# A change to a kernel

A Trainium2 kernel in raw Bass. Each change is traced through the code before it is run; then its result is given, and at the end why.

## The inputs

From the reference program:

~~~python
D_MODEL = 1024
BATCH = 1
SEQ = 256
DEPTH = 2
POOL_WINDOWS = (2, 4, 8, 16)
POOL_GROUP = 128
POOL_WIDTH = POOL_GROUP * len(POOL_WINDOWS)
ATTN_HEADS = 8
HEAD_DIM = 64
ATTN_WIDTH = ATTN_HEADS * HEAD_DIM
MOBA_BLOCK = 256
MOBA_TOPK = 3
Q_CHUNK = 64
RNN_BLOCKS = 10
RNN_BLOCK = 128
RNN_WIDTH = RNN_BLOCKS * RNN_BLOCK
RNN_CONV = 4
RG_C = 8.0
D_FF = 2816
FFN_CONV = 3
EPS = 1e-6
NEG_INF = -1e30
N_EVEN = (DEPTH + 1) // 2
N_ODD = DEPTH // 2
PLE_DIM = 256
Q_BLOCK = 128
MLA_HEADS = 8
MLA_Q_RANK = 256
MLA_KV_RANK = 128
MLA_NOPE = 64
MLA_ROPE = 32
MLA_V = 64
ROPE_THETA = 10000.0
DIFF_HEADS = 4
DIFF_QK = 64
DIFF_V = 128
WIN_HEADS = 8
WIN_KV_HEADS = 2
WIN_GROUP = WIN_HEADS // WIN_KV_HEADS
WIN_HEAD_DIM = 64
WINDOW = 128
N_ALIBI = DIFF_HEADS + WIN_HEADS
N_BRANCH = 3
BRANCH_WIDTH = 512
CONV_WIDTH = 3
IN_COLS = sum(IN_SPLITS)
_drawn_inputs = setup_inputs
def setup_inputs(seed=0):
    out = dict(first_inputs(seed))
    for name, value in second_inputs(seed + 1).items():
        if name != "x":
            out[name + "_2"] = value
    return out
def setup_inputs(seed=0):
    import zlib
    import numpy as np
    out = dict(_drawn_inputs(seed))
    spreads = {}
    factors = {'pa_q_gain': 4.505,
     'pa_k_gain': 4.939,
     'rg_b_a': 8.0,
     'rg_b_x': 8.0,
     'ffn_conv_b': 3.988,
     'g_q_lora_2': 8.0,
     'g_kv_lora_2': 8.0,
     'g_mla_q_2': 8.0,
     'g_mla_k_2': 8.0,
     'g_diff_q_2': 3.311,
     'g_diff_k_2': 3.445,
     'lam_q1_2': 9.197,
     'lam_q2_2': 8.0,
     'lam_k2_2': 5.05,
     'g_diff_out_2': 3.131,
     'g_win_q_2': 8.0,
     'g_win_k_2': 8.0,
     'conv_b_2': 5.702,
     'g_ple_2': 2.692,
     'g_ple_in_2': 7.198}
    for name, (base, spread) in spreads.items():
        noise = np.random.default_rng([zlib.crc32(name.encode()), seed]).standard_normal(out[name].shape)
        drawn = base * np.exp(spread * noise) if base else spread * noise
        out[name] = jnp.asarray(drawn.astype(out[name].dtype))
    for name, factor in factors.items():
        out[name] = (out[name] * factor).astype(out[name].dtype)
    return out
~~~

## The kernel

This version passes the check below. Parts that the changes do not touch are left out, as marked.

~~~python
from contextlib import ExitStack
import concourse.bass as bass
from concourse import mybir
ALU = mybir.AluOpType
ACT = mybir.ActivationFunctionType
AX = mybir.AxisListType
F32 = mybir.dt.float32
F32R = mybir.dt.float32r
I32 = mybir.dt.int32
P = 128
S = 256
D = 1024
# ... lines 13 to 30 left out
RG_ORDER = ("g0", "x0", "g1", "x1", "g2", "x2", "g3", "o0", "x3", "o1", "x4", "g4", "o2", "o3", "o4")
RG_STORED = ("g0", "x0", "g1", "x1", "o0", "g2", "x2", "o1", "g3", "x3", "o2", "g4", "x4", "o3", "o4")
RG_FILL = ("g1", "g2", "g3", "o1", "g4")
# ... lines 34 to 37 left out
def unit_bases():
    at, out = 0, {}
    for st in STAGES:
        out[st] = at
        at += UNITS[kind(st)]
    return out, at
CONSTS = [("ident", P), ("ones", P), ("perm", P), ("pick", 32), ("rpick", 32), ("kpick", 16), ("spread", 8 * P),
# ... lines 45 to 52 left out
def columns(table):
    at, out = 0, {}
    for name, w in table:
        out[name] = (at, w)
        at += w
    return out, at
def build(nc, W, XT, CON, CON0, VEC, PW, RW, PE_T, POSR, POSC, LAM, OUT, stages=STAGES):
# ... lines 60 to 63 left out
    with ExitStack() as ctx:
# ... lines 65 to 88 left out
        qk = sb("qk", [P, 25, S])
# ... lines 90 to 125 left out
        names = """con_in gain_in vec_in pos_in pa_in pool_in rg_in pe_in out_done
# ... lines 127 to 135 left out
            rgelu rtx xcv rmm rsig rth rm rsb rgy ryhi ry_ready
# ... lines 137 to 139 left out
        sems = {n: sem(n) for n in names}
# ... lines 141 to 159 left out
        B = {s: base[s] - first for s in used}
# ... lines 161 to 291 left out
        def _(sp):
# ... lines 293 to 303 left out
            at, of = con_at["spread"][0], con_from["spread"][0]
            rat, rof = con_at["rspread"][0], con_from["rspread"][0]
            for n in range(NRAW, N_UNITS):
                sp.wait_ge(sems["lo_done"], n - NRAW + 1)
                sp.dma_start(raw[:, n % NRAW], W[stored(n)]).then_inc(raw_in[n % NRAW], 16)
                if n == NRAW:
                    for g in range(4):
                        rows = slice(32 * g, 32 * g + 32)
                        sp.dma_start(con[rows, at:at + 2 * P], CON[0:32, of:of + 2 * P]).then_inc(sems["spread_in"], 16)
# ... lines 313 to 331 left out
        def _(act):
# ... lines 333 to 339 left out
            def after(n, i=None):
                if i is None:
                    while state["split"] <= min(n + 3, N_UNITS - 1):
                        split(state["split"])
                        state["split"] += 1
                else:
                    split(n + 3, i)
# ... lines 347 to 515 left out
                if p >= 2:
                    act.wait_ge(sems["w_used"], ub + 25 + p - 1)
                    after(ub + 25 + p - 2)
                nc.scalar.activation(y_hi[:, p % 2].rearrange("p a n -> p (a n)"), ot_tiles(s, p), ACT.Copy)\
                    .then_inc(sems["bhi"], 1)
            def attention(s, fillers):
                n = PLAN[kind(s)]["maps"]
                for i in range(n + 1):
                    if kind(s) == "hy" and i == n - 2:
                        branch_input(s, 0)
                        branch_input(s, 1)
                    early = i % 2 == 1 and i < n and not att_maps(s)[i]["dist"]
                    if early:
                        softmax(s, i)
                    if i:
                        for u in uses(s, i - 1):
                            turn(s, u)
                    if i < n and not early:
                        softmax(s, i)
                    if i in fillers:
                        after(fillers[i])
                    if kind(s) == "hy" and i == 9:
                        act.wait_ge(sems["od_ss"], hys.index(s) + 1)
                        nc.scalar.activation(odr[:], odss[:], ACT.Sqrt, bias=eps, scale=1.0 / 128)\
                            .then_inc(sems["od_root"], 1)
                for u in uses(s, n):
                    turn(s, u)
            def to_h(s, src, j):
                nc.scalar.activation(pair(h_hi, j), pair(src, j), ACT.Copy).then_inc(sems["h2hi"], 1)
            def pa(s):
                ub = B[s]
                norm(s)
                for e in range(4):
                    after(ub + e)
                    evacuate(s, e, pair(qk, e), set_slot(s, e))
                set_root(s, 0, 64, 4)
                for e in (4, 5):
                    after(ub + e)
                    token_values(s, e, 512 * (e - 4)).then_inc(sems["in_ev"], 1)
                attention(s, {1: ub + 6, 3: ub + 7})
                act.wait_ge(sems["vec_in"], 16)
                for j in range(2):
                    act.wait_ge(sems["pm_done"], j + 1)
                    for t in range(2):
                        last = nc.scalar.activation(hf[:, 2 * j + t], bank[j][:, t * S:(t + 1) * S], ACT.Copy,
                                                    scale=v_("pool_scale", 2 * j + t))
                    last.then_inc(sems["psc"], 1)
                    act.wait_ge(sems["psc"], j + 1)
                    to_h(s, hf, j)
                for p in range(2):
                    act.wait_ge(sems["pt_ev"], use_no(s, ("pair", p)) + 1)
                    to_h(s, hf, 2 + p)
                for n in range(8, 11):
                    after(ub + n)
            def rg_constants():
                link(nc.scalar.activation(rgt[:, 0], lamr, ACT.Abs))
                nc.scalar.activation(rgt[:, 1], rgt[:, 0], ACT.Exp, scale=-1.0).then_inc(sems["rgc_act"], 1)
                act.wait_ge(sems["rgc_act"], 1)
                nc.scalar.activation(rgt[:, 2], rgt[:, 1], ACT.Ln, bias=1.0).then_inc(sems["rgc_act"], 1)
            def rg(s):
                norm(s)
                c0 = scaled_before(s)
                at = lambda u: B[s] + RG_ORDER.index(u)
                def scaled(u):
                    act.wait_ge(sems["scaled"], c0 + RG_SCALED.index(u) + 1)
                def gelu(k):
                    scaled(f"g{k}")
                    g = pair(qk, (1, 11)[k % 2])
                    nc.scalar.activation(g, g, ACT.Gelu_apprx_tanh).then_inc(sems["rgelu"], 1)
                def branch(k):
                    scaled(f"x{k}")
                    for t in range(2):
                        last = nc.scalar.activation(qk[:, t], bank[5][:, t * S:(t + 1) * S], ACT.Identity,
                                                    bias=v_("rgv", 16 * k + 8 * t + 4), scale=v_("rgv", 16 * k + 8 * t + 3))
                    last.then_inc(sems["rtx"], 1)
                after(at("g0"))
                gelu(0)
                branch(0)
                after(at("x0"))
                act.wait_ge(sems["rgc_ready"], 1)
# ... lines 596 to 601 stand in the diff
                    for t in range(2):
                        last = nc.scalar.activation(qk[:, 6 + t], bank[7][:, t * S:(t + 1) * S], ACT.Tanh, bias=hb(t, 6),
# ... lines 604 to 622 stand in the diff
                    else:
                        gelu(k)
                        after(at("o3"))
            def hy(s):
                L, ub, c = hys.index(s), B[s], s[-1]
                norm(s)
                after(ub)
                evacuate(s, 0, ot[:, 0], pair(sq, 0))
                after(ub + 1)
                evacuate(s, 1, ot[:, 1], pair(sq, 1))
                for e in (2, 3, 4, 5):
                    after(ub + e)
                    if e == 2:
                        act.wait_ge(sems["cst_done"], 2 * L + 2)
                        for j, (dim, w) in enumerate(((256, 0), (128, 1))):
                            nc.scalar.activation(crs[:, j], bank[6][:, j * S:(j + 1) * S], ACT.Sqrt, bias=eps,
                                                 scale=1.0 / dim).then_inc(sems["crms"], 1)
                    evacuate(s, e, pair(qk, e - 2), set_slot(s, e - 2))
                act.wait_ge(sems["cf_done"], L + 1)
                nc.scalar.activation(y_hi[:, 0].rearrange("p a n -> p (a n)"), ot[:, 0], ACT.Copy)
                nc.scalar.activation(y_hi[:, 1, 0], ot[:, 1, 0:S], ACT.Copy).then_inc(sems["chi"], 1)
                sqs = lambda k: set_slot(s, k)
                after(ub + 6)
                evacuate(s, 6, qk[:, 8:10].rearrange("p a n -> p (a n)"), sqs(4))
                set_root(s, 0, 64, 4)
                evacuate(s, 7, qk[:, 13:15].rearrange("p a n -> p (a n)"), sqs(5))
                evacuate(s, 8, qk[:, 15:17].rearrange("p a n -> p (a n)"), sqs(6))
                after(ub + 7)
                evacuate(s, 9, qk[:, 17:19].rearrange("p a n -> p (a n)"), sqs(7))
                evacuate(s, 10, qk[:, 19:21].rearrange("p a n -> p (a n)"), sqs(8))
                evacuate(s, 11, qk[:, 21:23].rearrange("p a n -> p (a n)"), sqs(9))
                krs = sqs(10)
                nc.scalar.activation(krs[:, 0:S], cq[:, 3], ACT.Square).then_inc(sems["krsq"], 1)
                evacuate(s, 12, val[:, 1024:1536])
                evacuate(s, 13, val[:, 1536:2048])
                after(ub + 8)
                set_root(s, 1, 96, 11)
                after(ub + 9)
                evacuate(s, 14, qk[:, 10:12].rearrange("p a n -> p (a n)"), sqs(11))
                after(ub + 10)
                act.wait_ge(sems["scaled"], scale_no(s, 15))
                token_values(s, 15, 2048, S, 128)
                b = bank[(total(s, "groups") + 15) % 2]
                nc.scalar.activation(qk[:, 12], b[:, 0:S], ACT.Copy)
                nc.scalar.activation(sqs(12)[:, 0:S], b[:, 0:S], ACT.Square).then_inc(sems["in_ev"], 1)
                after(ub + 11)
                token_values(s, 16, 0).then_inc(sems["in_ev"], 1)
                set_root(s, 2, 64, 13)
                token_values(s, 17, 512).then_inc(sems["in_ev"], 1)
                after(ub + 12)
                attention(s, {2 * j + 1: ub + 13 + j for j in range(12)})
                act.dma_start(val[:, 0:512], PE_T[int(c)]).then_inc(sems["pe_in"], 16)
                act.wait_ge(sems["in_ev"], total(s, "groups") + 30)
                for b in range(3):
                    g = wide[:, 8 * b:8 * b + 8].rearrange("p a n -> p (a n)")
                    nc.scalar.activation(g, g, ACT.Sigmoid).then_inc(sems["sig_done"], 1)
                    if b:
                        branch_input(s, b + 1)
                branch_input(s, 4)
                branch_input(s, 5)
                after(ub + 29)
                for j in range(4):
                    act.wait_ge(sems["mg_up"], 4 * L + j + 1)
                    to_h(s, sq, j)
                after(ub + 30)
                act.wait_ge(sems["pe_in"], 16 * (L + 1))
                nc.scalar.activation(y_hi[:, 1].rearrange("p a n -> p (a n)"), val[:, 0:512], ACT.Copy).then_inc(sems["pehi"], 1)
                for n in range(31, 34):
                    after(ub + n)
            def ple(s):
                L, ub = ples.index(s), B[s]
                norm(s)
                after(ub + 1)
                i = used.index(s) + 1
                for b in range(4):
                    act.wait_ge(sems["scaled"], scaled_before(s) + b + 1)
                    nc.scalar.activation(pair(wide, 8 + b), bank[b][:], ACT.Sigmoid).then_inc(sems["ple_ev"], 1)
                    if i < len(used):
                        if b == 2:
                            act.wait_ge(sems["w_used"], ub + 4)
# ... lines 703 to 727 left out
        def _(dve):
# ... lines 729 to 735 left out
            def after(n, i=None):
                if i is None:
                    while state["split"] <= min(n + 3, N_UNITS - 1):
                        split(state["split"])
                        state["split"] += 1
                else:
                    split(n + 3, i)
# ... lines 743 to 805 left out
            def ffn(s):
# ... lines 807 to 810 left out
                def conv(t, tap, sh, s0, i):
                    o = vec_at[cols][0] + 4 * (nt * s0 + t) + tap
                    w = vec[:, o:o + 1] if i is None else vec[:, bass.ds(i * (8 * nt) + o, 1)]
                    z = ff_banks(s0)[t // 2]
                    a = (t % 2) * S
                    dst = T[:, t, max(sh, 0):S + min(sh, 0)]
                    src = z[:, a + max(-sh, 0):a + S - max(sh, 0)]
                    return V.scalar_tensor_tensor(out=dst, in0=src, scalar=w, in1=dst, op0=ALU.mult, op1=ALU.add)
                taps = ((1, 1), (0, 2)) if causal else ((0, 1), (2, -1))
                def step(s0, i=None):
# ... lines 821 to 830 left out
                    conv(0, *taps[0], s0, i)
                    link(conv(1, *taps[0], s0, i))
                    conv(0, *taps[1], s0, i)
                    conv(1, *taps[1], s0, i).then_inc(sems["cvu" if causal else "cvg"], 1)
# ... lines 835 to 840 left out
                    if causal:
                        dve.wait_ge(sems["tg"], cdone(1))
                        conv(2, *taps[0], s0, i)
                        link(conv(3, *taps[0], s0, i))
                        conv(2, *taps[1], s0, i)
                        conv(3, *taps[1], s0, i).then_inc(sems["cvg"], 1)
# ... lines 847 to 1017 left out
                    scale_group(s, e)
                    after(ub + e)
                dve.wait_ge(sems["vec_in"], 16)
                for name, w, dim in [("pa_gain", 4, 64)] + [(f"{n}{L}", w, dim) for L in range(2) for n, w, dim in (
                        ("g_diff", 4, 64), ("g_win", 4, 64), ("g_mla", 6, 96))]:
                    last = V.tensor_scalar(v_(name, 0, w), v_(name, 0, w), dim ** -0.5, None, ALU.mult)
                link(last)
                set_scale(s, 0)
                for k in range(4):
                    head_norm(s, k, (2 * k, 2 * k + 1), (v_("pa_gain", 2 * k), v_("pa_gain", 2 * k + 1)))
                after(ub + 5)
                dve.wait_ge(sems["pa_in"], 16)
                attention(s, {1: (ub + 6, 6, pool_u[:, 0:2, 8:8 + S]), 3: (ub + 7, 7, pool_u[:, 2:4, 8:8 + S])})
                for n in range(8, 11):
                    after(ub + n)
                update(s, 0)
            def rg_constants():
                dve.wait_ge(sems["rgc_act"], 2)
                e, ln, u, msk, t = rgt[:, 1], rgt[:, 2], rgt[:, 3], rgt[:, 4], rgt[:, 5]
                link(V.tensor_scalar(u, e, 1.0, -1.0, ALU.add, ALU.add))
                link(V.tensor_scalar(msk, u, 0.0, None, ALU.is_equal))
                link(V.tensor_tensor(u, u, msk, ALU.add))
                link(V.tensor_tensor(ln, ln, msk, ALU.add))
                link(V.reciprocal(u, u))
                link(V.tensor_tensor(ln, ln, u, ALU.mult))
                link(V.tensor_tensor(ln, ln, e, ALU.mult))
                link(V.tensor_scalar(t, lamr, -1.0, 0.0, ALU.mult, ALU.max))
                link(V.tensor_tensor(t, t, ln, ALU.add))
                V.tensor_scalar(cpos, t, 4.0, None, ALU.mult)
                V.tensor_scalar(rgh, v_("rgv", 0, 16 * RG_STEPS), 0.5, None, ALU.mult)
                V.tensor_scalar(cneg, t, -4.0, None, ALU.mult).then_inc(sems["rgc_ready"], 1)
            def rg(s):
                norm(s)
                at = lambda u: B[s] + RG_ORDER.index(u)
                def gate(k):
                    dve.wait_ge(sems["w_used"], at(f"g{k}") + 1)
                    g = qk[:, 2:4] if k % 2 == 0 else qk[:, 22:24]
                    V.tensor_tensor(g, bank[4][:].rearrange("p (a n) -> p a n", a=2),
                                    rinv.unsqueeze(1).broadcast_to([P, 2, S]), ALU.mult).then_inc(sems["scaled"], 1)
                def branch(k):
                    dve.wait_ge(sems["w_used"], at(f"x{k}") + 1)
                    scale(bank[5])
                def conv(k):
                    dve.wait_ge(sems["rtx"], k + 1)
                    for sh in (1, 2, 3):
                        for t in range(2):
                            dst = qk[:, t, sh:S]
                            last = V.scalar_tensor_tensor(out=dst, in0=bank[5][:, t * S:(t + 1) * S - sh],
                                                          scalar=v_("rgv", 16 * k + 8 * t + 3 - sh), in1=dst, op0=ALU.mult,
                                                          op1=ALU.add)
                        if sh < 3:
                            link(last)
                    last.then_inc(sems["xcv"], 1)
                def gates(k):
                    dve.wait_ge(sems["rsig"], k + 1)
                    link(V.scalar_tensor_tensor(out=pair(qk, 8), in0=pair(qk, 3), scalar=1.0, in1=pair(qk, 0), op0=ALU.add,
                                                op1=ALU.mult))
                    dve.wait_ge(sems["rth"], k + 1)
                    link(V.tensor_tensor(pair(qk, 6), pair(qk, 5), pair(qk, 5), ALU.mult))
                    V.scalar_tensor_tensor(out=pair(qk, 6), in0=pair(qk, 6), scalar=1.0, in1=pair(qk, 4),
                                           op0=ALU.add, op1=ALU.mult).then_inc(sems["rm"], 1)
                def scan(k):
                    dve.wait_ge(sems["rsb"], k + 1)
                    link(V.tensor_tensor(pair(qk, 8), pair(qk, 8), pair(qk, 7), ALU.mult))
                    for t in range(2):
                        last = V.tensor_tensor_scan(qk[:, 18 + t], qk[:, 10 + t], qk[:, 16 + t], 0.0, ALU.mult, ALU.add)
                    link(last)
                def out(k):
                    dve.wait_ge(sems["rgelu"], k + 1)
                    if k:
                        dve.wait_ge(sems["ry_ready"], k)
                    V.tensor_tensor(pair(qk, 10), pair(qk, 9), pair(qk, (1, 11)[k % 2]), ALU.mult).then_inc(sems["rgy"], 1)
                    dve.wait_ge(sems["rgy"], k + 1)
                    if k >= 2:
                        dve.wait_ge(sems["w_used"], at(f"o{k - 2}") + 1)
                    V.tensor_copy(pair(y_hi[:, k % 2], 0), pair(qk, 10)).then_inc(sems["ryhi"], 1)
                gate(0)
                after(at("g0"))
                branch(0)
                conv(0)
# ... lines 1098 to 1105 stand in the diff
                        after(at("o0"))
                        branch(k + 1)
# ... lines 1108 to 1115 stand in the diff
                        scan(k)
                        out(k)
                        after(at("o3"))
                    if k + 1 < RG_STEPS:
                        after(at(f"x{k + 1}"))
                update(s, 0)
            def rotate(dst, n, src_bank, rope):
                dve.wait_ge(sems["rope_mm"], rope + 1)
                tmp = lg[:, 0, 0:n * S].rearrange("p (a n) -> p a n", a=n)
                src = src_bank[:, 0:n * S].rearrange("p (a n) -> p a n", a=n)
                C = geo[:, 2].unsqueeze(1).broadcast_to([P, n, S])
                Z = geo[:, 3].unsqueeze(1).broadcast_to([P, n, S])
                V.tensor_tensor(tmp, src, Z, ALU.mult)
                link(V.tensor_tensor(dst, dst, C, ALU.mult))
                return V.tensor_tensor(dst, dst, tmp, ALU.add)
            def hy(s):
                L, ub, c = hys.index(s), B[s], s[-1]
                norm(s)
                scale_group(s, 0)
                V.tensor_scalar(nsink, v_(f"sink{c}", 0, 8), -1.0, None, ALU.mult)
                after(ub)
                scale_group(s, 1)
                after(ub + 1)
                for e in range(2, 7):
                    scale_group(s, e)
                    after(ub + e)
                    if e in (2, 3):
                        j, tiles = ((0, (0, 1)), (1, (2,)))[e - 2]
                        dve.wait_ge(sems["crms"], 2 * L + j + 1)
                        link(V.reciprocal(crs[:, j], crs[:, j]))
                        for t in tiles:
                            last = V.scalar_tensor_tensor(out=cq[:, t], in0=cq[:, t],
                                                          scalar=v_(f"g_cq{c}", t) if j == 0 else v_(f"g_ckv{c}"),
                                                          in1=crs[:, j], op0=ALU.mult, op1=ALU.mult)
                        if j:
                            last.then_inc(sems["cf_done"], 1)
                            V.tensor_scalar(crs[:, 2], cq[:, 3], v_(f"g_krope{c}"), None, ALU.mult)\
                                .then_inc(sems["kro_done"], 1)
                set_scale(s, 0)
                for k in range(4):
                    head_norm(s, k, (2 * k, 2 * k + 1), (v_(f"g_diff{c}", 2 * k), v_(f"g_diff{c}", 2 * k + 1)))
                after(ub + 7)
                dve.wait_ge(sems["kro_done"], 2 * L + 1)
                rotate(crs[:, 2:3], 1, bank[7], 2 * L).then_inc(sems["kro_done"], 1)
                after(ub + 8)
                set_scale(s, 1)
                scale_group(s, 14)
                after(ub + 9)
                gm = lambda t: v_(f"g_mla{c}", t)
                head_norm(s, 4, (17, 18), (gm(4), gm(5)))
                head_norm(s, 5, (13, 14), (gm(0), gm(1)))
                head_norm(s, 6, (15, 16), (gm(2), gm(3)))
                head_norm(s, 7, (19, 20), (gm(6), gm(7)))
                scale_group(s, 15)
                after(ub + 10)
                head_norm(s, 8, (21, 22), (gm(8), gm(9)))
                dve.wait_ge(sems["bc_done"], total(s, "pairs") + 10)
                dve.wait_ge(sems["kro_done"], 2 * L + 2)
                V.tensor_tensor(qk[:, 23:25], crs[:, 2:3].broadcast_to([P, 2, S]),
                                spread_bank(s, 9)[:].rearrange("p (a n) -> p a n", a=2), ALU.mult)\
                    .then_inc(sems["qk_done"], 1)
                rotate(qk[:, 17:19], 2, bank[7], 2 * L + 1).then_inc(sems["rope_done"], 1)
                set_scale(s, 2)
                after(ub + 11)
                gw = lambda t: v_(f"g_win{c}", t)
                head_norm(s, 10, (8, 9), (gw(0), gw(1)))
                head_norm(s, 11, (10, 11), (gw(2), gw(3)))
                head_norm(s, 12, (12,), (gw(4),))
                attention(s, {2 * j + 1: (ub + 13 + j, 18 + j, wide[:, 2 * j:2 * j + 2]) for j in range(12)})
                for b in range(3):
                    dve.wait_ge(sems["sig_done"], 3 * L + b + 1)
                    after(ub + 25 + 2 * b)
                    for j in range(4):
                        acc_ready(dve, s, b, j)
                        g = pair(wide, 4 * b + j)
                        V.tensor_tensor(g if b else pair(sq, j), g, bank[j][:], ALU.mult).then_inc(sems["br_up"], 1)
                        if b:
                            dve.wait_ge(sems["br_up"], 12 * L + 4 * b + j + 1)
                            last = V.tensor_tensor(pair(sq, j), pair(sq, j), g, ALU.add)
                            if b == 2:
# ... lines 1196 to 1226 left out
        def _(pool):
# ... lines 1228 to 1258 left out
            at = lambda name, j, w: con[:, con_at[name][0] + j:con_at[name][0] + j + w]
            link(G.memset(con[:, con_at["heads"][0]:con_at["spread"][0]], 0.0))
            pool.wait_ge(sems["pick_in"], 16)
            G.tensor_copy(at("heads", 2, 2), picks[:, 14:16])
            G.tensor_copy(at("rope", 0, 4), picks[:, 36:40])
            G.tensor_copy(at("krope", 0, 4), picks[:, 72:76]).then_inc(sems["picked"], 1)
# ... lines 1265 to 1293 left out
        def _(pe):
# ... lines 1295 to 1578 left out
            def rg(s):
                rw = wide[:, 0:10].rearrange("p a n -> p (a n)")
                c0 = scaled_before(s)
                at = lambda u: B[s] + RG_ORDER.index(u)
                def columns(u, b):
                    unit(at(u))
                    column_tile(at(u), 0, bank[b][:, 0:S])
                    column_tile(at(u), 1, bank[b][:, S:2 * S]).then_inc(sems["w_used"], 1)
# ... lines 1587 to 1593 left out
                def branch(k):
                    if k:
                        pe.wait_ge(sems["xcv"], k)
                    columns(f"x{k}", 5)
# ... lines 1598 to 1602 left out
                        pe.wait_ge(sems["rsig"], k)
# ... lines 1604 to 1607 left out
                def second(k):
                    pe.wait_ge(sems["ry_ready"], k + 1)
                    onto(s, 0, at(f"o{k}"), y_parts(k % 2), k == 0, k == RG_STEPS - 1)
                gate(0)
                branch(0)
                gate(1)
                gates(0)
                branch(1)
                gate(2)
                gates(1)
                branch(2)
# ... lines 1619 to 1621 left out
                branch(3)
                second(1)
                gates(3)
                branch(4)
# ... lines 1626 to 1732 left out
def const_table():
    import numpy as np
    at, width = columns(CONSTS)
    c = np.zeros((P, width), np.float32)
    def put(name, a):
        o, w = at[name]
# ... lines 1739 to 1898 left out
~~~

## The check

Each version is built for the chip and then run in the instruction-level simulator with its race detector on. The run must end, and the outputs must be finite and agree with the reference within bounds. A version can fail by a data race, a semaphore race, a deadlock, NaN or inf, wrong values, a read of memory that it has not written, or a refusal by the build. The simulator fills memory that was never written with NaN and refuses most reads of bytes that still belong to an earlier tile. The race detector takes semaphore waits and drains, with what follows from them, as order. Queue order serves between TensorE's matmuls and transposes, except in the row-tile case below; on another engine it does not order a compute instruction's write after an earlier compute instruction's read, whatever the distance. It also counts as data races, when nothing orders them, two engines on one PSUM bank and 32-partition quadrant, reads included; two matmuls from different row tiles of one tiling mode into one bank and quadrant; and two Pool instructions in which different Q7 cores both read or both write the same 16 partitions, the cores being counted from each operand's start partition. A wait on an engine's compute instruction covers its earlier compute instructions. Most reads of SBUF or PSUM bytes last written under another tensor's name are refused, padding included.

## Change 1, to the kernel above

~~~diff
--- before.py
+++ after.py
@@ -596,6 +596,7 @@
                 for k in range(RG_STEPS):
                     hb = lambda t, c: rgh[:, 16 * k + 8 * t + c:16 * k + 8 * t + c + 1]
                     col = lambda v, t: v[:, 2 * k + t:2 * k + t + 1]
+                    after(at(RG_FILL[k]))
                     act.wait_ge(sems["rmm"], k + 1)
                     for t in range(2):
                         nc.scalar.activation(qk[:, 4 + t], bank[6][:, t * S:(t + 1) * S], ACT.Tanh, bias=hb(t, 5), scale=0.5)
@@ -604,19 +605,22 @@
                                                     scale=0.5)
                     last.then_inc(sems["rsig"], 1)
                     act.wait_ge(sems["rsig"], k + 1)
+                    if k:
+                        act.wait_ge(sems["rgy"], k)
                     for t in range(2):
                         nc.scalar.activation(qk[:, 10 + t], qk[:, 4 + t], ACT.Exp, scale=col(cneg, t), bias=col(cneg, t))
                     for t in range(2):
                         last = nc.scalar.activation(qk[:, 8 + t], qk[:, 4 + t], ACT.Tanh, scale=col(cpos, t),
                                                     bias=col(cpos, t))
                     last.then_inc(sems["rth"], 1)
-                    after(at(RG_FILL[k]))
+                    if k in (0, 1, 3):
+                        branch(k + 1)
                     act.wait_ge(sems["rm"], k + 1)
                     nc.scalar.activation(pair(qk, 7), pair(qk, 6), ACT.Sqrt, scale=0.25).then_inc(sems["rsb"], 1)
                     if k == 2:
                         after(at("o0"))
+                        branch(k + 1)
                     if k + 1 < RG_STEPS:
-                        branch(k + 1)
                         if k < 3:
                             gelu(k + 1)
                         after(at(f"x{k + 1}"))
@@ -1098,8 +1102,8 @@
                 after(at("x0"))
                 gate(1)
                 for k in range(RG_STEPS):
+                    after(at(RG_FILL[k]))
                     gates(k)
-                    after(at(RG_FILL[k]))
                     if k == 2:
                         scan(k)
                         out(k)
@@ -1108,8 +1112,8 @@
                         conv(k + 1)
                     elif k + 1 < RG_STEPS:
                         branch(k + 1)
+                        conv(k + 1)
                         scan(k)
-                        conv(k + 1)
                         out(k)
                         gate((2, 3, None, 4)[k])
                     else:
~~~

### Trace

1. Hunks in order.
 - ACT `rg`: `after(at(RG_FILL[k]))` moves ahead of the `rmm` wait (weight splits, `w_used`).
 - ACT: a new wait `rgy >= k` for k>0 precedes the Exp into `qk[:, 10 + t]`. `branch(k + 1)` (reads bank 5, writes `qk[:, 0:2]`, increments `rtx`) moves ahead of the `rm` wait for k = 0, 1, 3. For k = 2 it stays after `after(at("o0"))`.
 - DVE: `after(at(RG_FILL[k]))` moves ahead of `gates(k)`.
 - DVE: `conv(k + 1)` moves ahead of `scan(k)` for k = 0, 1, 3 (bank 5, `qk[:, 0:2]`, `rtx`, `xcv`).

2. Unit numbers from RG_ORDER: g0 0, x0 1, g1 2, x1 3, g2 4, x2 5, g3 6, o0 7, x3 8, o1 9, x4 10, g4 11, o2 12, o3 13, o4 14. `after(n)` splits through n+3. The body of `split` is left out; taking it to wait for use of the unit three back, does an earlier fill block?
 - k=0: after(2) needs PE `gate(1)`, which precedes `gates(0)`. DVE already waited for g1.
 - k=1: after(4) needs `gate(2)`, printed before `gates(1)`. DVE waited for g2 at the end of trip 0.
 - k=2: after(6) needs g3, which DVE `gate(3)` awaited at the end of trip 1.
 - k=3: after(9) needs `second(1)`, printed between `branch(3)` and `gates(3)`. It waits `ry_ready` 2, fed by `out(1)` in DVE trip 1.
 - k=4: after(11) needs g4, which DVE `gate(4)` awaits at the end of trip 3.
 None of these needs the `rsig`, `rm` or `rth` of its own trip.

3. Does ACT `branch(k+1)` overwrite `qk[:, 0:2]` while `gates(k)` still reads `pair(qk, 0)`? The `rm` wait no longer stands before it. `branch` starts with `scaled(f"x{k}")`, here x1, x2 or x4. That increment comes from DVE `branch(k+1)`, issued after `gates(k)`. The wait covers earlier DVE instructions, and the reading STT is also linked. PE's reads for `gates(k)` are covered by `rmm` k+1, awaited earlier in the same ACT trip.

4. Does that wait make a cycle? Trip 0: DVE `gates(0)` needs `rsig` 1 and `rth` 1, both incremented before ACT's branch. DVE then waits `w_used` for x1; PE issues it after `gates(0)` with `xcv` >= 1, already met. ACT sends `rtx` 2, DVE `conv(1)` runs, ACT sees `rm` 1, runs Sqrt and sends `rsb` 1, and `scan(0)` runs. Trip 1: x2 is unit 5, split by after(2); PE needs `xcv` 2, given by `conv(1)`. Trip 3: x4 is unit 10, split by after(7) in trip 2; PE needs `xcv` 4, given by `conv(3)`. Trip 2 keeps scan, out, `after(o0)`, branch on DVE, against Sqrt, `after(o0)`, branch on ACT, so both sides meet.

5. Early `conv(k+1)` raises `xcv` before `scan(k)` ends, so PE `gates(k+1)` and ACT trip k+1 may start while the scan runs. Which of the scan's inputs could ACT overwrite? It reads tiles 10-11, 14-15 and 16-17.
 - Tiles 4-7 are written first by trip k+1. Their readers are ACT itself and DVE `gates(k)`, covered by `rm` k+1.
 - Exp writes 10-11. The new `act.wait_ge(sems["rgy"], k)` at trip k is met by `out(k-1)`, issued after the linked `scan(k-1)`. In trip 1 the value is 1 from `out(0)`; in trip 4 it is 4 from `out(3)`.
 - Sqrt writes 14-15 after the same wait.
 - Tiles 16-17 are rewritten by DVE `gates(k+1)`, behind `link(last)` of the scan.
 The exposure that the reorder opens is closed by the added wait.

6. Can the `rgy` wait stall for ever? `out(0)` to `out(3)` need `rgelu` 1 to 4. `gelu(0)` runs before the loop, and `gelu(1)` to `gelu(3)` run in ACT trips 0 to 2. `out(2)` needs o0 and `out(3)` needs o1; `second(1)` precedes `gates(3)` on PE. Each comes a trip ahead.

7. Bank 5: DVE scales, then ACT reads after `scaled`, then `conv` reads after `rtx`, then PE rewrites after `xcv`. One engine at a time holds it. Banks 6 and 7 stay guarded by `pe.wait_ge(sems["rsig"], k)`; bank 4 users are unmoved.

8. Same-engine hazards. `gates(k+1)` reads `conv(k+1)` output; its `rsig` wait follows `rmm`, whose products need the convolved tile. Lines of PE `gates` are partly left out, so that link is not fully visible, though the change leaves it alone. `conv`'s last op has no link, but the following scan touches other tiles. Tiles 12-13, read by Sqrt(k), are rewritten only after `rth` k+2, which covers that Sqrt.

9. The `scaled` sequence on DVE stays g0, x0, g1, x1, g2, x2, g3, x3, x4, g4, so ACT's indices into RG_SCALED still fit. The arithmetic is unchanged.

10. Forecast: no fault found. The riskiest new access is the trip k Exp into `qk[:, 10 + t]` beside `scan(k-1)`, closed by `act.wait_ge(sems["rgy"], k)`. What risk remains lies in the unseen bodies of `split` and PE `gates`.

Verdict before the run: it passes the check (chance of passing: 88 in 100).

### Result

The version passed the check. It also gave the right result on a Trainium2 chip.

## Why change 1 passed

A near version failed with a data race:

~~~text
RaceCondition: Single-core race (core 0)
WRITE(qk) without proper synchronization with prior op READ(qk) which is DVE instruction #295, but this WRITE is only synchronized with DVE instructions through #293.
Prior Instruction I-3410 : DVE TensorScalarPtr wait:S[dve_chain]>=55 out=[dt.float32@qk_set+4608:[[6400, 128], [1, 256]]] in=[dt.float32@qk_set+2560:[[6400, 128], [1, 256]], 0, dt.float32@qk_set+4096:[[6400, 128], [1, 256]]] op0=AluOpType.mult reverse0=False op1=AluOpType.add reverse1=False apply_transpose=False is_tensor_scalar_addr=False is_scalar_tensor_tensor=True is_tensor_tensor_scan=True negate_second_output=False 
[cut]
~~~

From that version to this one:

~~~diff
--- before.py
+++ after.py
@@ -606,4 +606,6 @@
                     last.then_inc(sems["rsig"], 1)
                     act.wait_ge(sems["rsig"], k + 1)
+                    if k:
+                        act.wait_ge(sems["rgy"], k)
                     for t in range(2):
                         nc.scalar.activation(qk[:, 10 + t], qk[:, 4 + t], ACT.Exp, scale=col(cneg, t), bias=col(cneg, t))
~~~

The most exposed place is the ACT `Exp` into `qk[:, 10 + t]`, because `scan(k-1)` reads those tiles. With `conv(k + 1)` after the scan, the conv's `xcv` increment also covered the scan. It now comes first, so PE, and through `rmm` likely ACT, can go on while the scan still reads. The line that keeps it right is `act.wait_ge(sems["rgy"], k)`: the k-th `rgy` comes from `out(k-1)`, issued after that scan's `link(last)`, and a wait on an engine's compute instruction covers its earlier compute instructions.

The near version lacks only this wait. Its message names a DVE instruction with `is_tensor_tensor_scan=True`. The offsets divided by 256 give inputs in tiles 10 and 16 and output in tile 18, so it is the t = 0 scan. The text of the writing instruction is cut; it is likely the ACT `Exp` into tile 10. "through #293" likely marks the last conv operation, followed by the multiply and then scan #295.

The deciding rule, semaphore waits as order, comes from the statement of the check; the message applies it. The skill's overview page also says that engines synchronize only through semaphores.

The trace in hindsight. The forecast was right. Step 5 decided it: it asked which scan inputs ACT could overwrite once `xcv` rises early, and closed tiles 10-11 with the added wait. Recounted, trip 1 waits for 1 from `out(0)` and trip 4 for 4 from `out(3)`. The near version's race is on a tile that scan #295 reads, most likely tile 10, the place that step 10 called riskiest. Step 2 assumed the body of `split`; step 8 and the path through `rmm` in step 3 rest on left-out PE `gates` lines, and PE's issue of `g3`, `g4` and `second(0)` is unprinted as well. The pass in the simulator settles these doubts for the check; the separate chip run gave the right result.

To carry over. When a semaphore-raising producer is moved ahead of another compute operation on the same engine, list what that operation still reads and writes, and check that every later cross-engine write to those tiles, and every later cross-engine read of what it writes, is still ordered after it by waits and drains or what follows from them, for example by a wait on that operation itself or on a compute instruction or drain of that engine issued after it.
